# A change to a kernel

A Trainium2 kernel in raw Bass. Each change is traced through the code before it is run; then its result is given, and at the end why.

## The inputs

From the reference program:

~~~python
D_MODEL = 2048
BATCH = 1
SEQ = 256
DEPTH = 2
CHUNK = 64
Q_BLOCK = 128
EPS = 1e-6
M_HEADS = 4
M_DQK = 128
M_DV = 256
F_HEADS = 8
F_DH = 128
G_HEADS = 4
G_DK = 256
G_DV = 512
G_RANK = 16
G_TAU = 16.0
D_FF = 5632
CONV_W = 3
N_EVEN = (DEPTH + 1) // 2
N_ODD = DEPTH // 2
EVEN_SIZES = (M_HEADS * M_DQK, M_HEADS * M_DQK, M_HEADS * M_DV, M_HEADS * M_DV, 2 * M_HEADS,
              F_HEADS * F_DH, F_HEADS * F_DH, F_HEADS * F_DH, F_HEADS)
EVEN_IN = sum(EVEN_SIZES)
EVEN_OUT = M_HEADS * M_DV + F_HEADS * F_DH
ODD_SIZES = (G_HEADS * G_DK, G_HEADS * G_DK, G_HEADS * G_DV, G_HEADS * G_DV, G_RANK)
ODD_IN = sum(ODD_SIZES)
ODD_OUT = G_HEADS * G_DV
kernel_name = "hybrid_mlstm_fox_gla_convffn_block"
_drawn_inputs = setup_inputs
def setup_inputs(seed: int = 0) -> dict:
    key = jax.random.key(seed)
    ks = jax.random.split(key, 24)
    nrm = jax.random.normal
    d = D_MODEL
    x = nrm(ks[0], (BATCH, SEQ, d), jnp.float32)
    c = nrm(ks[1], (BATCH, d), jnp.float32)
    ada_w = nrm(ks[2], (DEPTH, d, 6 * d), jnp.float32) * (0.5 * d ** -0.5)
    ada_b = 0.02 * nrm(ks[3], (DEPTH, 6 * d), jnp.float32)
    norm_w = 1.0 + 0.05 * nrm(ks[4], (DEPTH, 4, d), jnp.float32)
    even_in_w = nrm(ks[5], (N_EVEN, d, EVEN_IN), jnp.float32) * d ** -0.5
    i_b = 0.1 * nrm(ks[6], (N_EVEN, M_HEADS), jnp.float32)
    f_b = jnp.linspace(3.0, 6.0, M_HEADS)[None, :] + 0.1 * nrm(ks[7], (N_EVEN, M_HEADS), jnp.float32)
    m_gate_b = jnp.concatenate([i_b, f_b], axis=-1)
    m_norm_w = 1.0 + 0.05 * nrm(ks[8], (N_EVEN, M_HEADS * M_DV), jnp.float32)
    fox_f_b = jnp.linspace(1.0, 4.0, F_HEADS)[None, :] + 0.1 * nrm(ks[9], (N_EVEN, F_HEADS), jnp.float32)
    even_out_w = nrm(ks[10], (N_EVEN, EVEN_OUT, d), jnp.float32) * EVEN_OUT ** -0.5
    odd_in_w = nrm(ks[11], (N_ODD, d, ODD_IN), jnp.float32) * d ** -0.5
    gla_a_w2 = nrm(ks[12], (N_ODD, G_RANK, G_HEADS * G_DK), jnp.float32) * G_RANK ** -0.5
    gla_a_b = 0.1 * nrm(ks[13], (N_ODD, G_HEADS * G_DK), jnp.float32)
    gla_norm_w = 1.0 + 0.05 * nrm(ks[14], (N_ODD, G_HEADS * G_DV), jnp.float32)
    odd_out_w = nrm(ks[15], (N_ODD, ODD_OUT, d), jnp.float32) * ODD_OUT ** -0.5
    ffn_in_w = nrm(ks[16], (DEPTH, d, 2 * D_FF), jnp.float32) * d ** -0.5
    ffn_conv_w = nrm(ks[17], (DEPTH, CONV_W, 1, 2 * D_FF), jnp.float32) * CONV_W ** -0.5
    ffn_conv_b = 0.02 * nrm(ks[18], (DEPTH, 2 * D_FF), jnp.float32)
    ffn_out_w = nrm(ks[19], (DEPTH, D_FF, d), jnp.float32) * D_FF ** -0.5
    return {"x": x, "c": c, "ada_w": ada_w, "ada_b": ada_b, "norm_w": norm_w,
            "even_in_w": even_in_w, "m_gate_b": m_gate_b, "m_norm_w": m_norm_w,
            "fox_f_b": fox_f_b, "even_out_w": even_out_w, "odd_in_w": odd_in_w,
            "gla_a_w2": gla_a_w2, "gla_a_b": gla_a_b, "gla_norm_w": gla_norm_w,
            "odd_out_w": odd_out_w, "ffn_in_w": ffn_in_w, "ffn_conv_w": ffn_conv_w,
            "ffn_conv_b": ffn_conv_b, "ffn_out_w": ffn_out_w}
def setup_inputs(seed=0):
    import zlib
    import numpy as np
    out = dict(_drawn_inputs(seed))
    spreads = {}
    factors = {'m_norm_w': 4.709, 'gla_a_b': 3.974, 'gla_norm_w': 3.87, 'ffn_conv_b': 3.638}
    for name, (base, spread) in spreads.items():
        noise = np.random.default_rng([zlib.crc32(name.encode()), seed]).standard_normal(out[name].shape)
        drawn = base * np.exp(spread * noise) if base else spread * noise
        out[name] = jnp.asarray(drawn.astype(out[name].dtype))
    for name, factor in factors.items():
        out[name] = (out[name] * factor).astype(out[name].dtype)
    return out
~~~

## The kernel

This version passes the check below. Parts that the changes do not touch are left out, as marked.

~~~python
from contextlib import ExitStack
import numpy as np
import concourse.bass as bass
from concourse import mybir
F32 = mybir.dt.float32
F32R = mybir.dt.float32r
U8 = mybir.dt.uint8
ALU = mybir.AluOpType
ACT = mybir.ActivationFunctionType
AX_X = mybir.AxisListType.X
P = 128
T = 256
TB = T // P
D = 2048
DK = D // P
EPS = 1e-6
LAYERS = 2
M_HEADS, M_DQK, M_DV = 4, 128, 256
F_HEADS, F_DH = 8, 128
G_HEADS, G_DK, G_DV, G_RANK, G_TAU = 4, 256, 512, 16, 16.0
D_FF = 5632
CONV_W = 3
GATES = 16
UNIT = DK * P
RAW_SLOTS, SPLIT_SLOTS = 4, 2
# ... lines 26 to 33 stand in the diff
class Phase:
    def __init__(self, kind, layer, bodies, units, ada, group=0, dest=0, side=None, side0=0):
        self.kind, self.layer, self.bodies, self.units, self.ada = kind, layer, bodies, units, ada
        self.group, self.dest, self.side, self.side0 = group, dest, side, side0
        self.per_body = sum(ada)
        self.k_units = len(range(0, FF_GROUPS[group], 4)) if kind == "ff_down" else 4
# ... lines 40 to 46 stand in the diff
        self.end = n + self.bodies * self.units
        self.a_end = a + self.bodies * self.per_body
        self.closes = self.per_body > 0 and self.a_end % PIECES == 0
        pairs += 2 * self.bodies if self.kind == "ff_up" else 0
        return self.end, t + self.bodies * self.tiles, self.a_end, pairs
    def token_unit(self, j):
        if self.kind == "mixed" and j < 8:
            return j % 2, tail(self)[0][j // 2], j < 2, j >= 6
        tile, g = divmod(j, self.k_units)
        return tile, g, g == 0, g == self.k_units - 1
    def straight(self, i):
        first = self.a0 + i * self.per_body
        return (i < self.head or i >= self.bodies - self.peel
                or any(a % PIECES in (0, PIECES - 1) for a in range(first, first + self.per_body)))
MQ, MK, MO, FQ, FK = 0, 4, 8, 16, 24
GQ, GK, GR = 0, 8, 16
# ... lines 63 to 74 stand in the diff
              Phase("ff_down", 0, 1, 12, (1, 2, 2, 1, 2, 2, 1, 2, 2, 1, 0, 0), 2),
              Phase("gates", 1, 1, 1, (0,)),
              Phase("columns", 1, 4, 4, (2,) * 4, dest=GQ, side="decay"),
# ... lines 78 to 84 left out
    for ph in phases:
        state = ph.place(*state)
        starts_gla = ph.side == "gla" and ph.side0 == 0
        ph.head = int(starts_gla or ph.sums or ph.norms or ph.kind in ("ff_up", "ff_down"))
# ... lines 89 to 95 left out
PHASES, UNITS = plan()
X_PIECES = ((0, 0, 1024), (0, 1024, 1024), (1, 0, 1024), (1, 1024, 512), (1, 1536, 512))
S_Y, S_X = 16, 24
# ... lines 99 to 104 stand in the diff
V_GNORM = V_MNORM + M_HEADS * M_DV // P
V_AB = V_GNORM + G_HEADS * G_DV // P
V_GATEB = V_AB + G_HEADS * G_DK // P
# ... lines 108 to 110 left out
V_END = V_CONV + LAYERS * FF_TILES * (CONV_W + 1)
V_AT = 32 * T
REGION = V_AT + TB * D
OWN = {("ff_up", None): 8, ("columns", "fox"): 6, ("values", "fox"): 12, ("columns", "mlstm"): 14,
       ("values", "gla"): 8, ("columns", "gla"): 8}
class Tally:
    def __init__(self, sem, start=0):
        self.sem, self.base, self.at, self.extra = sem, start, start, 0
    def tick(self, k=1):
        self.at = self.at + k
        self.extra += k
        return k
# ... lines 123 to 126 left out
        self.base, self.per, self.extra = self.at, per, 0
        self.at = self.at + i * per
    def leave(self, trips):
        assert self.extra == self.per, (self.extra, self.per)
        self.at = self.base + trips * self.per
def repeat(eng, ph, body):
    at = 0
    while at < ph.bodies:
# ... lines 135 to 137 left out
        ph.now = at
        if stop - at > 1:
            with eng.Fori(at, stop) as i:
                body(i)
            at = stop
        else:
            body(at)
# ... lines 145 to 151 stand in the diff
            return ctx.enter_context(nc.sbuf_tensor(name, shape, dt))
        def sem(name):
            return ctx.enter_context(nc.semaphore(name))
        def flat(ap):
            return ap.rearrange("p a t -> p (a t)")
        def split2(ap, b=TB):
            return ap.rearrange("p (b c) -> p b c", b=b)
        region_at = -(-nc.sbuf_base // 32) * 32
        region = sb("region", [P, REGION])
# ... lines 161 to 164 left out
        raw = sb("raw", [P, RAW_SLOTS, UNIT])
        hi = sb("hi", [P, SPLIT_SLOTS, UNIT], F32R)
        lo = sb("lo", [P, SPLIT_SLOTS, UNIT], F32R)
        piece = sb("piece", [P, ADA_SLOTS, PIECE])
        cond = sb("cond", [P, D])
        part = sb("part", [P, 2 * PIECES])
        vec = sb("vec", [P, V_END])
        mod = sb("mod", [P, SECTIONS, DK])
        alpha = sb("alpha", [P, DK])
        gamma = sb("gamma", [P, DK])
        ident = sb("ident", [P, P])
        ones = sb("ones", [P, T])
        causal = sb("causal", [P, TB, T])
        blocks = sb("blocks", [P, LEVELS, P], U8)
        gates = sb("gates", [GATES, T])
        extra = sb("extra", [P, 4 * T])
        stat = sb("stat", [P, 72])
        yf = flat(y[:, :, :])
        yt = split2(yf)
        values = split2(region[:, V_AT:REGION])
# ... lines 185 to 193 stand in the diff
        def row(k):
            return extra[0:GATES, (1 + k) * T:(2 + k) * T]
        def fox_part(k, a, b):
# ... lines 197 to 224 left out
        bank = [ctx.enter_context(nc.psum_tensor(f"bank{k}", [P, 512], F32)) for k in range(8)]
        s_raw = [sem(f"raw_ready{j}") for j in range(RAW_SLOTS)]
        s_hi = sem("hi_ready")
# ... lines 228 to 234 stand in the diff
        s_mod = sem("section_stored")
# ... lines 236 to 244 stand in the diff
        s_yg = sem("y_scaled_by_gamma")
        s_diag = sem("diagonal_ready")
        s_tp = sem("x_transposed")
        s_na = sem("normed_by_scalar")
        s_nv = sem("normed_by_vector")
        s_hh = sem("act_hi_ready")
        s_act = sem("act_ready")
# ... lines 252 to 256 left out
        s_alpha = sem("alpha_ready")
# ... lines 258 to 278 left out
        def unit(ph, i, j):
            return ph.n0 + i * ph.units + j
        def fox_pair(ph, i, j):
            return ph.side0 + (i if ph.units == 4 else j // 4), j % 4
# ... lines 283 to 314 stand in the diff
                    for j in range(ph.units):
                        n = unit(ph, i, j)
                        if not isinstance(n, int) or n + RAW_SLOTS + 1 < UNITS:
                            sp.wait_ge(s_lo, RAW_SLOTS + n + 2)
                            load_unit(n + RAW_SLOTS + 1, (ph.n0 + j + 1) % RAW_SLOTS)
                        if ph.a0 == PAUSE and ph.kind == "mixed" and j == 3:
                            sp.wait_ge(s["gla_stored"], G_HEADS)
                            for more in range(ADA_SLOTS):
# ... lines 323 to 332 stand in the diff
                    sp.dma_start(g_w2, w2_dram).then_inc(s["loaded_a_w2"], 16)
                straight = ph.per_body > 0 and ph.a_end in (PAUSE, SECTIONS * PIECES)
                kept, ph.peel = ph.peel, max(ph.peel, int(straight))
                repeat(sp, ph, body)
                ph.peel = kept
            for k, (tb, at, size) in enumerate(X_PIECES):
                sp.wait_ge(s_x, len(X_PIECES) * (2 * LAYERS - 1) + k + 1)
                sp.dma_start(out_dram[:, tb, at:at + size], x[:, tb, at:at + size]).then_inc(s_store, 16)
            sp.wait_ge(s_store, 16 * len(X_PIECES))
        @block.scalar
        def _(sc):
            def split(n, slot, raw_slot, uses):
                sc.wait_ge(s_raw[raw_slot], 16 * uses)
                sc.wait_ge(s_unit, n + 1)
                sc.activation(hi[:, slot, :], raw[:, raw_slot, :], ACT.Copy).then_inc(s_hi, 1)
            def split_next(ph, i, j):
                m = ph.n0 + j + 1
# ... lines 350 to 356 stand in the diff
                sc.activation(at_, at_, ACT.Sqrt, bias=bias, scale=scale).then_inc(s_root, 1)
            def token_root(at, size):
                root(stat[:, at:at + size], 1.0 / D, stat[:, S_EPS:S_EPS + 1])
            def square_x(q):
                for k, (tb, at, size) in enumerate(X_PIECES):
                    if q == 0:
                        sc.wait_ge(s_in["x"], 16)
                    else:
                        sc.wait_ge(s_x, len(X_PIECES) * (q - 1) + k + 1)
                    col = S_X + 3 * tb + k - 2 * tb
                    sc.activation(yt[:, tb, at:at + size], x[:, tb, at:at + size], ACT.Square,
                                  accum_out=stat[:, col:col + 1]).then_inc(s_xsq, 1)
                    if k == 1:
                        token_root(S_RHO, 1)
                token_root(S_RHO + 1, 1)
            def pre_norm(ph):
# ... lines 373 to 390 stand in the diff
                    high(p)
                scaled(4)
# ... lines 393 to 410 left out
            def gamma_row_dmas(ph, j):
                m = 2 * ph.layer + int(ph.kind == "ff_down")
                if j == 3:
                    sc.wait_ge(s_rows, m + 1)
                    sc.dma_start(row_dram.rearrange("a (k p) -> (a k) p", p=P), gamma_rows).then_inc(s_row_out, 16)
                if j == 5:
                    if ph.kind == "mixed":
                        sc.wait_ge(*((s["mlstm_stored"], 2 + M_HEADS) if ph.layer == 0 else (s["gla_stored"], G_HEADS)))
                    sc.wait_ge(s_row_out, 16 * (m + 1))
                    sc.dma_start(gamma_row, row_dram.broadcast_to([P, D])).then_inc(s_row, 16)
            def gate_ln():
                sc.wait_ge(s_evac, 2 + 1)
                sc.activation(gate_t1, gates[:, :], ACT.Abs).then_inc(s["gate_abs_exp"], 1)
                sc.wait_ge(s["gate_abs_exp"], 1)
                sc.activation(gate_t1, gate_t1, ACT.Exp, scale=-1.0).then_inc(s["gate_abs_exp"], 1)
                sc.wait_ge(s["gate_abs_exp"], 2)
                sc.activation(gate_t1, gate_t1, ACT.Ln, bias=1.0).then_inc(s["gate_log_ready"], 1)
# ... lines 428 to 430 left out
                return stat[:, c:c + 1]
            def before_split(ph, i, j):
# ... lines 433 to 438 stand in the diff
                                          scale=float(F_DH) ** -0.5).then_inc(s["fox_queries_staged"], 1)
                if ph.side == "mlstm" and j == 0:
                    sc.wait_ge(s["fox_stored"], 2 + F_HEADS)
                    sc.wait_ge(s["mlstm_stored"], 2 * (i + 1))
                    for k in range(2):
                        sc.activation(m_q(k), u_tile(MQ + 2 * i + k), ACT.Copy,
                                      scale=float(M_DQK) ** -0.5).then_inc(s["mlstm_queries_staged"], 1)
                if ph.side == "gla" and j == 0:
                    h = ph.side0 + i
                    if first_body(h):
                        sc.wait_ge(s_mac, PAUSE)
# ... lines 450 to 456 left out
            def exps(h, lv):
# ... lines 458 to 463 left out
                sc.activation(g_e[:, 0:T].rearrange("p (n c) -> p n c", c=b), halves(g_a, b, 1), ACT.Exp,
                              scale=1.0 / G_TAU)
                sc.activation(g_e[:, T:2 * T].rearrange("p (n c) -> p n c", c=b), halves(g_r, b, 0), ACT.Exp,
                              scale=1.0 / G_TAU).then_inc(s["gla_level_decays"], 1)
# ... lines 468 to 570 left out
            def gate_work(ph, j):
# ... lines 572 to 578 left out
                    gla_squares(G_HEADS)
                if ph.layer == 1 and j == 2:
# ... lines 581 to 588 stand in the diff
                sc.activation(gelu_g[:, slot, :], conv_g[:, slot, :], ACT.Gelu_apprx_tanh).then_inc(s_gelu, 1)
            def to_mid(ph, q, slot):
                sc.wait_ge(s_mul, ph.pairs + q + 3)
                sc.activation(flat(mid[:, bass.ds(q, 1), 0:T]), ff_m[:, slot, :], ACT.Copy).then_inc(s_mh, 1)
# ... lines 593 to 604 stand in the diff
                if ph.kind == "mixed":
                    gate_tail(ph)
# ... lines 607 to 633 left out
                if ph.sums:
                    square_y(ph, CHUNKS - 1)
                    token_root(S_R, TB)
# ... lines 637 to 642 stand in the diff
                    gp.wait_ge(s_in["blocks"], 16)
                    gp.tensor_copy(blocks[:, :, :].rearrange("p l t -> p (l t)"), extra[:, :])\
                      .then_inc(s["masks_ready"], 1)
                if ph.kind == "values" and ph.layer == 0 and ph.side is None:
                    gp.wait_ge(s_evac, 2 + ph.t0 + ph.tiles)
                    gp.wait_ge(s["gate_columns_ready"], 1)
                    with gp.Fori(0, F_HEADS // 2) as i:
                        gp.wait_ge(s["fox_attended"], 2 * (i + 1))
# ... lines 651 to 653 left out
                if ph.side == "mlstm":
                    gp.wait_ge(s_evac, 2 + ph.t0)
                    gp.wait_ge(s["fox_stored"], 2 + F_HEADS)
                    with gp.Fori(0, M_HEADS // 2) as i:
                        gp.wait_ge(s["mlstm_squares_summed"], 2 * (i + 1))
# ... lines 659 to 683 left out
        def _(ve):
            own = Tally(s_v)
            roots = Tally(s_root)
            def mine():
                ve.wait_ge(s_v, own.at)
            def split(n, slot, raw_slot):
                ve.wait_ge(s_hi, n + 1)
                ve.tensor_tensor(lo[:, slot, :], raw[:, raw_slot, :], hi[:, slot, :].bitcast(F32),
                                 ALU.subtract).then_inc(s_lo, 1)
            def split_next(ph, i, j):
                m = ph.n0 + j + 1
                if isinstance(i, int) and unit(ph, i, j) + 1 >= UNITS:
                    return
                split(unit(ph, i, j) + 1, m % SPLIT_SLOTS, m % RAW_SLOTS)
            def summed(src, half, at_):
                return ve.scalar_tensor_tensor(out=src, in0=src, scalar=1.0, in1=cond[:, half * PIECE:(half + 1) * PIECE],
                                               op0=ALU.mult, op1=ALU.mult, accum_out=part[:, bass.ds(at_, 1)])
            def close_section(sec):
                two = part[:, sec % 2 * PIECES:(sec % 2 + 1) * PIECES].rearrange("p (k two) -> p k two", two=2)
                ve.wait_ge(s_mac, (sec + 1) * PIECES)
                ve.tensor_tensor(mod[:, sec, :], two[:, :, 0], two[:, :, 1], ALU.add).then_inc(s_pair, 1)
                ve.wait_ge(s_pair, sec + 1)
                ve.tensor_tensor(mod[:, sec, :], mod[:, sec, :], vec[:, V_ADAB + sec * DK:V_ADAB + (sec + 1) * DK],
                                 ALU.add).then_inc(s_mod, 1)
# ... lines 708 to 712 left out
            def rooted(dst):
                ve.wait_ge(s_root, roots.step())
                ve.reciprocal(dst, dst).then_inc(s_v, own.tick())
                mine()
            def norm_weight(layer, part):
                scl = 6 * layer + 3 * part + 1
                w = V_NORM + (4 * layer + 2 * part) * DK
                ve.wait_ge(s_mod, scl + 1)
                ve.scalar_tensor_tensor(out=alpha[:, :], in0=mod[:, scl, :], scalar=1.0, in1=vec[:, w:w + DK],
                                        op0=ALU.add, op1=ALU.mult).then_inc(s_alpha, 1)
            def x_sum(q, tb):
                ve.wait_ge(s_xsq, len(X_PIECES) * q + (2, 5)[tb])
                ve.tensor_reduce(stat[:, S_RHO + tb:S_RHO + tb + 1], stat[:, S_X + 3 * tb:S_X + 3 * tb + 3], AX_X,
                                 ALU.add).then_inc(s_mean, 1)
            def x_diag(q, tb):
                rho = stat[:, S_RHO + tb:S_RHO + tb + 1]
                rooted(rho)
                ve.tensor_scalar(diag[:, tb, :], ident[:, :], rho, None, ALU.mult).then_inc(s_diag, 1)
            def pre_norm(ph):
# ... lines 732 to 747 stand in the diff
                    low(p)
                scaled(5)
# ... lines 750 to 754 left out
            def gate_weight(layer, part):
                w = V_NORM + (4 * layer + 2 * part + 1) * DK
                ve.wait_ge(s_mod, 6 * layer + 3 * part + 3)
                ve.tensor_tensor(gamma[:, :], mod[:, 6 * layer + 3 * part + 2, :], vec[:, w:w + DK],
                                 ALU.mult).then_inc(s_gamma, 1)
            def gamma_to_rows(ph):
                m = 2 * ph.layer + int(ph.kind == "ff_down")
                ve.wait_ge(s_gt, m + 1)
                ve.tensor_copy(gamma_rows, bank[4][0:DK, 0:P]).then_inc(s_rows, 1)
            def by_gamma(ph, chunk, first=0, last=TB):
                m = 2 * ph.layer + int(ph.kind == "ff_down")
                at = slice(chunk * 512, (chunk + 1) * 512)
# ... lines 767 to 1008 left out
            ve.memset(stat[:, S_X + 2:S_X + 3], 0.0)
            ve.memset(stat[:, S_EPS:S_EPS + 1], EPS).then_inc(s_v, own.tick())
# ... lines 1011 to 1046 stand in the diff
                    ve.wait_ge(s["gate_transposed"], 1)
                    ve.tensor_copy(stat[:, 32:32 + TB * GATES], bank[7][:, 0:TB * GATES])\
                      .then_inc(s["gate_columns_ready"], 1)
# ... lines 1050 to 1054 left out
                def body(i, ph=ph, late_gamma=late_gamma):
                    k = 0
                    def sum_piece(k):
                        a = ph.a0 + i * ph.per_body + k
# ... lines 1059 to 1068 stand in the diff
                            split_next(ph, i, j)
                        after_split(ph, i, j)
                        if ph.kind == "mixed" and first_body(i):
# ... lines 1072 to 1148 left out
                if ph.sums:
                    post_norm(ph, between)
                else:
# ... lines 1152 to 1161 stand in the diff
                    for _ in range(3):
                        pe.matmul(bank[7][:, 0:P], ident[:, :], ident[:, :], start=True, stop=True)
            def x_first_transposes(q):
# ... lines 1165 to 1181 stand in the diff
                    i_ = pe.transpose(dst[:, sb_ * T + tb * P:sb_ * T + (tb + 1) * P],
                                      src[:, tb, sb_ * P:(sb_ + 1) * P], ident[:, :])
                return i_
# ... lines 1185 to 1292 left out
                i_.then_inc(s["gla_squares_summed"], 1)
            pe.sem_inc(s_unit, SPLIT_SLOTS)
            pe.sem_inc(s["fox_attended"], 2)
# ... lines 1296 to 1306 stand in the diff
                if ph.side == "fox" and ph.side0 == 0:
                    pe.wait_ge(s["gate_rows_ready"], 1)
                    for tb in range(TB):
# ... lines 1310 to 1312 left out
                def columns(ph, i, j, slot):
                    pe.wait_ge(s_evac, ph.t0 + i * ph.tiles + j + 1)
                    dst = bank[2 * ((ph.t0 + j) % 2)][:, 0:T]
                    for at in range(DK):
                        kt = at
                        if first_body(i) and j == 0 and ph.norms and kt % 2 == 0:
# ... lines 1319 to 1325 stand in the diff
                        pe.matmul(dst, w_hi, act[:, kt, 0:T], start=at == 0, stop=False)
                        pe.matmul(dst, w_hi, act[:, kt, T:2 * T], start=False, stop=False)
                        i_ = pe.matmul(dst, w_lo, act[:, kt, 0:T], start=False, stop=at == DK - 1)
                    return i_
                def tokens(ph, i, j, slot):
                    tile, group, opens, closes = ph.token_unit(j)
                    tile_no = ph.t0 + tile
                    src = mid if ph.kind == "ff_down" else act
                    if opens:
                        pe.wait_ge(s_evac, ph.t0 + i * ph.tiles + tile + 1)
                    if ph.kind == "mixed" and first_body(i) and tile == 0:
                        pe.wait_ge(s["gated_lo_ready"], 4 * ph.layer + j // 2 + 1)
                    for q in range(4):
                        kt = 4 * group + q
                        if ph.kind == "ff_down" and first_body(i) and tile == 0:
                            pe.wait_ge(s_mid, ph.pairs - FF_GROUPS[ph.group] + kt + 1)
# ... lines 1342 to 1352 left out
                def body(i, ph=ph):
                    for j in range(ph.units):
                        slot = (ph.n0 + j) % SPLIT_SLOTS
# ... lines 1356 to 1375 left out
def kernel(x, c, ada_w, ada_b, norm_w, even_in_w, m_gate_b, m_norm_w, fox_f_b, even_out_w, odd_in_w, gla_a_w2,
# ... lines 1377 to 1379 left out
    (x, c, ada_w, ada_b, norm_w, even_in_w, m_gate_b, m_norm_w, fox_f_b, even_out_w, odd_in_w, gla_a_w2, gla_a_b,
     gla_norm_w, odd_out_w, ffn_in_w, ffn_conv_w, ffn_conv_b, ffn_out_w) = (
        np.asarray(v) for v in (x, c, ada_w, ada_b, norm_w, even_in_w, m_gate_b, m_norm_w, fox_f_b, even_out_w,
# ... lines 1383 to 1389 stand in the diff
    units = np.zeros((UNITS, P, UNIT), np.float32)
    n = 0
    for layer in range(LAYERS):
# ... lines 1393 to 1409 left out
        for i in range(mixer.bodies):
            for j in range(mixer.units):
                chunk, group = mixer.token_unit(j)[0:2]
# ... lines 1413 to 1430 left out
    vec = np.zeros((P, V_END), np.float32)
# ... lines 1432 to 1445 left out
    for tb in range(TB):
        causal[:, tb][tok[None, :] > (tok[tb * P:(tb + 1) * P])[:, None]] = NEG
    blocks = np.zeros((P, LEVELS, P), np.float32)
    a, b = np.arange(P)[:, None], np.arange(P)[None, :]
    blocks[:, 0][a == b] = 1
    for lv in range(1, LEVELS):
        size = 1 << (lv - 1)
# ... lines 1453 to 1458 stand in the diff
        "x_in": np.ascontiguousarray(x[0].reshape(TB, P, D).transpose(1, 0, 2)),
        "identity": np.eye(P, dtype=np.float32),
# ... lines 1461 to 1472 left out
~~~

## The check

Each version is built for the chip and then run in the instruction-level simulator with its race detector on. The run must end, and the outputs must be finite and agree with the reference within bounds. A version can fail by a data race, a semaphore race, a deadlock, NaN or inf, wrong values, a read of memory that it has not written, or a refusal by the build. The simulator fills memory that was never written with NaN and refuses most reads of bytes that still belong to an earlier tile.

## Change 1, to the kernel above

~~~diff
--- before.py
+++ after.py
@@ -26,8 +26,9 @@
 PIECE = 1024
 PIECES = D // P * (D // PIECE)
 SECTIONS = 6 * LAYERS
-ADA_SLOTS = 2
+ADA_SLOTS, EARLY_SLOTS = 2, 4
 HEAD_SLOTS = 8
+HEAD_USES = DK // RAW_SLOTS
 FF_GROUPS = (16, 16, 12)
 LEVELS = 8
 NEG = -1e30
@@ -40,7 +41,7 @@
         self.tokens = kind in ("values", "mixed", "ff_down")
         self.tiles = units // self.k_units if self.tokens else units
         self.sums = kind == "mixed" or (kind == "ff_down" and group == len(FF_GROUPS) - 1)
-        self.norms = kind == "gates" or (kind == "ff_up" and group == 0)
+        self.norms = (kind == "gates" and layer == 1) or (kind == "ff_up" and group == 0)
         self.peel = self.head = 0
     def place(self, n, t, a, pairs):
         self.n0, self.t0, self.a0, self.pairs = n, t, a, pairs
@@ -63,12 +64,11 @@
 def plan():
     no, down = (0,) * 4, (1, 2, 2, 1) * 4
     phases = [Phase("gates", 0, 1, 1, (0,)),
-              Phase("columns", 0, 4, 4, (2,) * 4, dest=FQ),
-              Phase("values", 0, 1, 8, (2, 1) * 4, dest=M_HEADS * M_DV),
-              Phase("columns", 0, 2, 4, (2,) * 4, dest=MQ, side="fox"),
-              Phase("values", 0, 1, 8, (2,) * 8, side="fox", side0=2),
-              Phase("columns", 0, 2, 4, (1,) * 4, dest=MO, side="mlstm"),
-              Phase("mixed", 0, 1, 16, (0, 0, 0, 0, 1, 1, 1, 1, 1, 2, 2, 1, 1, 1, 0, 0)),
+              Phase("values", 0, 1, 8, (2,) * 8, dest=M_HEADS * M_DV),
+              Phase("columns", 0, 2, 4, (3,) * 4, dest=MQ, side="fox"),
+              Phase("values", 0, 1, 8, (3, 2) * 4, side="fox", side0=2),
+              Phase("columns", 0, 2, 4, (2,) * 4, dest=MO, side="mlstm"),
+              Phase("mixed", 0, 1, 16, (0, 0, 0, 1, 1, 2, 2, 2, 2, 2, 2, 2, 2, 2, 0, 0)),
               Phase("ff_up", 0, 8, 4, (1,) * 4, 0), Phase("ff_down", 0, 1, 16, down, 0),
               Phase("ff_up", 0, 8, 4, (1,) * 4, 1), Phase("ff_down", 0, 1, 16, down, 1),
               Phase("ff_up", 0, 6, 4, (1,) * 4, 2),
@@ -99,6 +99,15 @@
 S_R, S_RHO, S_EPS, S_WARM = 64, 66, 68, 69
 CHUNKS = D // 512
 PAUSE = next(ph for ph in PHASES if ph.side == "gla").a0
+EARLY_END = next(ph for ph in PHASES if ph.side == "mlstm").a0
+assert (EARLY_END - 2 * PIECES) % EARLY_SLOTS == 0
+def piece_slot(ph, k):
+    a = ph.a0 - 2 * PIECES + k
+    if ph.a0 < EARLY_END:
+        assert ph.bodies == 1 or ph.per_body % EARLY_SLOTS == 0
+        return a % EARLY_SLOTS, a // EARLY_SLOTS, ph.per_body // EARLY_SLOTS
+    early = EARLY_END - 2 * PIECES
+    return ((a - early) % ADA_SLOTS, early // EARLY_SLOTS + (a - early) // ADA_SLOTS, ph.per_body // ADA_SLOTS)
 V_ADAB = 0
 V_NORM = V_ADAB + SECTIONS * DK
 V_MNORM = V_NORM + LAYERS * 4 * DK
@@ -145,7 +154,7 @@
             at += 1
 def first_body(i):
     return isinstance(i, int) and i == 0
-def program(nc, w_dram, ada_dram, c_dram, vec_dram, x_dram, ident_dram, causal_dram, blocks_dram, w2_dram, row_dram,
+def program(nc, w_dram, head_dram, ada_dram, c_dram, vec_dram, x_dram, ident_dram, causal_dram, blocks_dram, w2_dram, row_dram,
             out_dram):
     with ExitStack() as ctx:
         def sb(name, shape, dt=F32):
@@ -185,9 +194,11 @@
         conv_a, conv_g, gelu_g, ff_m = (split2(region[:, V_AT + k * 2 * T:V_AT + (k + 1) * 2 * T], 2)
                                         for k in range(4))
         diag = split2(region[:, V_AT:V_AT + T])
+        zeros = region[0:1, V_AT + 5 * T:V_AT + 7 * T]
         junk = region[:, V_AT + T:V_AT + 5 * T]
         gamma_rows = region[0:DK, V_AT + 7 * T:V_AT + 7 * T + P]
         gamma_row = region[:, V_AT + 8 * T:V_AT + 16 * T]
+        pieces = [piece[:, 0, :], piece[:, 1, :], yf[:, 0:PIECE], yf[:, PIECE:2 * PIECE]]
         gate_t1 = region[0:GATES, MO * T:(MO + 1) * T]
         gate_t2 = region[0:GATES, (MO + 1) * T:(MO + 2) * T]
         gate_rows = extra[0:GATES, 0:T]
@@ -228,7 +239,7 @@
         s_lo = sem("lo_ready")
         s_unit = sem("unit_done")
         s_evac = sem("tile_evacuated")
-        s_piece = [sem(f"piece_ready{j}") for j in range(ADA_SLOTS)]
+        s_piece = [sem(f"piece_ready{j}") for j in range(EARLY_SLOTS)]
         s_head = [sem(f"head_piece_ready{j}") for j in range(HEAD_SLOTS)]
         s_mac = sem("piece_summed")
         s_pair = sem("section_halves_added")
@@ -236,9 +247,20 @@
         s_in = {k: sem(f"loaded_{k}") for k in ("c", "vec", "x", "ident", "causal", "blocks")}
         s_cond = sem("cond_ready")
         s_ones = sem("ones_ready")
+        s_zeros = sem("zeros_ready")
         s_v = sem("vector_step")
         s_mean = sem("mean_square_ready")
         s_root = sem("root_ready")
+        s_xt = sem("head_transposed")
+        s_xta = sem("head_transposed_copied_by_scalar")
+        s_xtv = sem("head_transposed_copied_by_vector")
+        s_hmod = sem("head_modulation_ready")
+        s_hn = sem("head_normed")
+        s_hhi = sem("head_act_hi_ready")
+        s_hact = sem("head_act_ready")
+        s_slab = sem("head_unit_done")
+        s_hea = sem("head_evacuated_by_scalar")
+        s_hev = sem("head_evacuated_by_vector")
         s_xsq = sem("x_squares_summed")
         s_yt = sem("y_first_tokens_ready")
         s_ysq = sem("y_squares_summed")
@@ -283,32 +305,38 @@
         @block.sync
         def _(sp):
             sp.dma_start(cond[:, :], c_dram.broadcast_to([P, D])).then_inc(s_in["c"], 16)
-            def head_load(i, j):
-                src = ada_dram[bass.ds(i * HEAD_SLOTS + j, 1)].rearrange("a p n -> p (a n)")
-                sp.dma_start(region[:, j * PIECE:(j + 1) * PIECE], src).then_inc(s_head[j], 16)
-            for j in range(HEAD_SLOTS):
-                head_load(0, j)
-            sp.dma_start(vec[:, :], vec_dram).then_inc(s_in["vec"], 16)
             sp.dma_start(x[:, :, :], x_dram).then_inc(s_in["x"], 16)
             sp.dma_start(ident[:, :], ident_dram).then_inc(s_in["ident"], 16)
-            with sp.Fori(1, 2 * PIECES // HEAD_SLOTS) as i:
-                for j in range(HEAD_SLOTS):
-                    sp.wait_ge(s_mac, (i - 1) * HEAD_SLOTS + j + 1)
-                    head_load(i, j)
             def load_unit(n, slot):
                 src = w_dram[bass.ds(n, 1)].rearrange("a p n -> p (a n)")
                 sp.dma_start(raw[:, slot, :], src).then_inc(s_raw[slot], 16)
             def load_piece(a, slot):
                 src = ada_dram[bass.ds(a, 1)].rearrange("a p n -> p (a n)")
-                sp.dma_start(piece[:, slot, :], src).then_inc(s_piece[slot], 16)
-            for n in range(RAW_SLOTS):
-                load_unit(n, n)
+                sp.dma_start(pieces[slot], src).then_inc(s_piece[slot], 16)
+            for kt in range(DK):
+                for k in range(4):
+                    at, slot = 4 * kt + k, (4 * kt + k) % HEAD_SLOTS
+                    if at >= HEAD_SLOTS:
+                        sp.wait_ge(s_mac, at - HEAD_SLOTS + 1)
+                    src = ada_dram[PIECES * (1 - k // 2) + 2 * kt + k % 2]
+                    sp.dma_start(region[:, slot * PIECE:(slot + 1) * PIECE], src).then_inc(s_head[slot], 16)
+                if kt == 0:
+                    sp.dma_start(vec[:, :], vec_dram).then_inc(s_in["vec"], 16)
+                if kt >= RAW_SLOTS:
+                    sp.wait_ge(s_slab, kt - RAW_SLOTS + 1)
+                sp.dma_start(raw[:, kt % RAW_SLOTS, :], head_dram[kt]).then_inc(s_raw[kt % RAW_SLOTS], 16)
             for a in range(ADA_SLOTS):
                 load_piece(2 * PIECES + a, a)
             sp.dma_start(causal[:, :, :], causal_dram).then_inc(s_in["causal"], 16)
-            sp.dma_start(extra[:, :], blocks_dram).then_inc(s_in["blocks"], 16)
+            for n in range(RAW_SLOTS):
+                sp.wait_ge(s_slab, DK - RAW_SLOTS + n + 1)
+                load_unit(n, n)
+            sp.wait_ge(s_hact, DK)
+            for a in range(ADA_SLOTS, EARLY_SLOTS):
+                load_piece(2 * PIECES + a, a)
             sp.wait_ge(s_lo, RAW_SLOTS + 1)
             load_unit(RAW_SLOTS, 0)
+            sp.dma_start(extra[:, :], blocks_dram).then_inc(s_in["blocks"], 16)
             for ph in PHASES:
                 def body(i, ph=ph):
                     k = 0
@@ -323,10 +351,17 @@
                                 load_piece(PAUSE + more, more)
                         for _ in range(ph.ada[j]):
                             a = ph.a0 + i * ph.per_body + k
-                            if not isinstance(a, int) or not (a + ADA_SLOTS >= SECTIONS * PIECES
-                                                              or PAUSE <= a + ADA_SLOTS < PAUSE + ADA_SLOTS):
+                            if ph.a0 < EARLY_END:
+                                ahead = EARLY_SLOTS
+                                slot = piece_slot(ph, k)[0]
+                                wanted = not isinstance(a, int) or a + ahead < EARLY_END + ADA_SLOTS
+                            else:
+                                ahead, slot = ADA_SLOTS, k % ADA_SLOTS
+                                wanted = not isinstance(a, int) or not (a + ahead >= SECTIONS * PIECES
+                                                                        or PAUSE <= a + ahead < PAUSE + ADA_SLOTS)
+                            if wanted:
                                 sp.wait_ge(s_mac, a + 1)
-                                load_piece(a + ADA_SLOTS, k % ADA_SLOTS)
+                                load_piece(a + ahead, slot)
                             k += 1
                 if ph.kind == "gates" and ph.layer == 1:
                     sp.wait_ge(s["mlstm_stored"], 2 + M_HEADS)
@@ -350,7 +385,7 @@
                 if isinstance(i, int) and unit(ph, i, j) + 1 >= UNITS:
                     return
                 split(unit(ph, i, j) + 1, m % SPLIT_SLOTS, m % RAW_SLOTS,
-                      m // RAW_SLOTS + i * (ph.units // RAW_SLOTS) + 1)
+                      HEAD_USES + m // RAW_SLOTS + i * (ph.units // RAW_SLOTS) + 1)
             means = Tally(s_mean)
             def root(at_, scale=1.0, bias=0.0):
                 sc.wait_ge(s_mean, means.step())
@@ -373,18 +408,18 @@
                 q = 2 * ph.layer + int(ph.kind == "ff_up")
                 sh = 6 * ph.layer + 3 * int(ph.kind == "ff_up")
                 def scaled(p):
-                    sc.wait_ge(s_tp, 8 * q + p + 1)
+                    sc.wait_ge(s_tp, 8 * (q - 1) + p + 1)
                     for kt in (2 * p, 2 * p + 1):
                         i_ = sc.activation(y[:, kt, :], bank[4 + p % 4][:, (kt % 2) * T:(kt % 2 + 1) * T], ACT.Identity,
                                            bias=mod[:, sh, kt:kt + 1], scale=alpha[:, kt:kt + 1])
                     i_.then_inc(s_na, 1)
                 def high(p):
                     if p % 2 == 0:
-                        sc.wait_ge(s_na, 4 * q + p // 2 + 1)
+                        sc.wait_ge(s_na, 4 * (q - 1) + p // 2 + 1)
                     else:
-                        sc.wait_ge(s_nv, 4 * q + p // 2 + 1)
+                        sc.wait_ge(s_nv, 4 * (q - 1) + p // 2 + 1)
                     sc.activation(act[:, 2 * p:2 * p + 2, 0:T], y[:, 2 * p:2 * p + 2, :], ACT.Copy).then_inc(s_hh, 1)
-                sc.wait_ge(s_alpha, q + 1)
+                sc.wait_ge(s_alpha, q)
                 for p in (0, 2):
                     scaled(p)
                 for p in (0, 1):
@@ -433,6 +468,7 @@
                 if ph.side == "fox":
                     pair, r = fox_pair(ph, i, j)
                     if r == 0:
+                        sc.wait_ge(s_hea, 4)
                         sc.wait_ge(s["gate_columns_ready"], 1)
                         for k in range(2):
                             sc.activation(fox_q(k), u_tile(FQ + 2 * pair + k), ACT.Copy,
@@ -581,8 +617,30 @@
                     gla_root(G_HEADS)
                 if ph.layer == 1 and j == 4:
                     gated_to_act(ph, 3)
-            sc.wait_ge(s_in["c"], 16)
-            sc.activation(cond[:, :], cond[:, :], ACT.Silu).then_inc(s_cond, 1)
+            def head():
+                sc.wait_ge(s_in["c"], 16)
+                sc.activation(cond[:, :], cond[:, :], ACT.Silu).then_inc(s_cond, 1)
+                square_x(0)
+                for b in range(0, 8, 2):
+                    sc.wait_ge(s_xt, b + 1)
+                    sc.activation(y[:, 2 * b:2 * b + 2, :], split2(bank[b][:, :]), ACT.Copy).then_inc(s_xta, 1)
+                for kt in range(DK):
+                    b = kt // 2
+                    if b % 2 == 0:
+                        sc.wait_ge(s_xta, b // 2 + 1)
+                    else:
+                        sc.wait_ge(s_xtv, b // 2 + 1)
+                    sc.wait_ge(s_hmod, kt + 1)
+                    sc.activation(y[:, kt, :], y[:, kt, :], ACT.Identity, bias=mod[:, 0, kt:kt + 1],
+                                  scale=alpha[:, kt:kt + 1]).then_inc(s_hn, 1)
+                    sc.wait_ge(s_hn, kt + 1)
+                    sc.activation(act[:, kt, 0:T], y[:, kt, :], ACT.Copy).then_inc(s_hhi, 1)
+                split(0, 0, 0, HEAD_USES + 1)
+                sc.wait_ge(s_slab, DK)
+                for b in range(0, 8, 2):
+                    at = (FQ + 2 * b) * T
+                    sc.activation(region[:, at:at + 2 * T], bank[b][:, :], ACT.Copy).then_inc(s_hea, 1)
+            head()
             def gelu(ph, q, slot):
                 sc.wait_ge(s_evac, 2 + ph.t0 + 2 * q + 2)
                 sc.wait_ge(s_mul, ph.pairs + q + 1)
@@ -593,12 +651,8 @@
             for ph in PHASES:
                 if ph.norms:
                     q = 2 * ph.layer + int(ph.kind == "ff_up")
-                    if q > 0:
-                        split_next(ph, 0, 0)
+                    split_next(ph, 0, 0)
                     square_x(q)
-                    if q == 0:
-                        split(0, 0, 0, 1)
-                        split_next(ph, 0, 0)
                     pre_norm(ph)
                 if ph.kind == "values" and ph.layer == 0 and ph.side is None:
                     gate_ln()
@@ -637,6 +691,7 @@
         @block.gpsimd
         def _(gp):
             gp.memset(ones[:, :], 1.0).then_inc(s_ones, 1)
+            gp.memset(zeros, 0.0).then_inc(s_zeros, 1)
             gp.sem_inc(s_mul, 2)
             for ph in PHASES:
                 if ph is PHASES[0]:
@@ -732,16 +787,16 @@
                 q = 2 * ph.layer + int(ph.kind == "ff_up")
                 sh = 6 * ph.layer + 3 * int(ph.kind == "ff_up")
                 def scaled(p):
-                    ve.wait_ge(s_tp, 8 * q + p + 1)
+                    ve.wait_ge(s_tp, 8 * (q - 1) + p + 1)
                     for kt in (2 * p, 2 * p + 1):
                         i_ = ve.tensor_scalar(y[:, kt, :], bank[4 + p % 4][:, (kt % 2) * T:(kt % 2 + 1) * T],
                                               alpha[:, kt:kt + 1], mod[:, sh, kt:kt + 1], ALU.mult, ALU.add)
                     i_.then_inc(s_nv, 1)
                 def low(p):
-                    ve.wait_ge(s_hh, 8 * q + p + 1)
+                    ve.wait_ge(s_hh, 8 * (q - 1) + p + 1)
                     ve.tensor_tensor(act[:, 2 * p:2 * p + 2, T:2 * T], y[:, 2 * p:2 * p + 2, :],
                                      act[:, 2 * p:2 * p + 2, 0:T].bitcast(F32), ALU.subtract).then_inc(s_act, 1)
-                ve.wait_ge(s_alpha, q + 1)
+                ve.wait_ge(s_alpha, q)
                 for p in (1, 3):
                     scaled(p)
                 for p in (0, 1):
@@ -1011,36 +1066,59 @@
             mine()
             ve.sem_inc(s_lo, RAW_SLOTS)
             ve.sem_inc(s_evac, 2)
+            ve.sem_inc(s_pair, 2)
+            ve.sem_inc(s_mod, 2)
             ve.sem_inc(s["fox_stored"], 2)
             ve.sem_inc(s["mlstm_stored"], 2)
-            ve.wait_ge(s_cond, 1)
-            for sec in range(2):
-                trips = PIECES // HEAD_SLOTS
-                def eight_pieces(i, sec=sec, trips=trips):
-                    for j in range(HEAD_SLOTS):
-                        ve.wait_ge(s_head[j], 16 * (i + sec * trips + 1))
-                        summed(region[:, j * PIECE:(j + 1) * PIECE], j % 2, (i + sec * trips) * HEAD_SLOTS + j)\
+            def head_modulation(kt):
+                ve.wait_ge(s_mac, 4 * kt + 4)
+                for sec in (1, 0):
+                    two = part[:, sec * PIECES + 2 * kt:sec * PIECES + 2 * kt + 2]
+                    i_ = ve.scalar_tensor_tensor(out=mod[:, sec, kt:kt + 1], in0=two[:, 0:1], scalar=two[:, 1:2],
+                                                 in1=vec[:, V_ADAB + sec * DK + kt:V_ADAB + sec * DK + kt + 1],
+                                                 op0=ALU.add, op1=ALU.add)
+                i_.then_inc(s_v, own.tick())
+                mine()
+                ve.scalar_tensor_tensor(out=alpha[:, kt:kt + 1], in0=mod[:, 1, kt:kt + 1], scalar=1.0,
+                                        in1=vec[:, V_NORM + kt:V_NORM + kt + 1], op0=ALU.add,
+                                        op1=ALU.mult).then_inc(s_hmod, 1)
+            def head_low(kt):
+                ve.wait_ge(s_hhi, kt + 1)
+                ve.tensor_tensor(act[:, kt, T:2 * T], y[:, kt, :], act[:, kt, 0:T].bitcast(F32),
+                                 ALU.subtract).then_inc(s_hact, 1)
+            def head():
+                ve.wait_ge(s_in["ident"], 16)
+                for tb in range(TB):
+                    x_sum(0, tb)
+                    x_diag(0, tb)
+                ve.wait_ge(s_cond, 1)
+                for kt in range(DK):
+                    for k in range(4):
+                        at, slot = 4 * kt + k, (4 * kt + k) % HEAD_SLOTS
+                        sec = 1 - k // 2
+                        ve.wait_ge(s_head[slot], 16 * (at // HEAD_SLOTS + 1))
+                        summed(region[:, slot * PIECE:(slot + 1) * PIECE], k % 2, sec * PIECES + 2 * kt + k % 2)\
                           .then_inc(s_mac, 1)
-                eight_pieces(0)
-                if sec > 0:
-                    ve.wait_ge(s_in["ident"], 16)
-                    x_sum(0, 0)
-                    x_diag(0, 0)
-                    x_sum(0, 1)
-                    x_diag(0, 1)
-                    ve.wait_ge(s_in["vec"], 16)
-                    close_section(0)
-                with ve.Fori(1, trips) as i:
-                    eight_pieces(i)
-            split(0, 0, 0)
-            split_next(PHASES[0], 0, 0)
-            close_section(1)
-            norm_weight(0, 0)
+                    if kt == 0:
+                        ve.wait_ge(s_in["vec"], 16)
+                    head_modulation(kt)
+                    if kt == 0:
+                        for b in range(1, 8, 2):
+                            ve.wait_ge(s_xt, b + 1)
+                            ve.tensor_copy(y[:, 2 * b:2 * b + 2, :], split2(bank[b][:, :])).then_inc(s_xtv, 1)
+                    else:
+                        head_low(kt - 1)
+                head_low(DK - 1)
+                split(0, 0, 0)
+                ve.wait_ge(s_slab, DK)
+                for b in range(1, 8, 2):
+                    at = (FQ + 2 * b) * T
+                    ve.tensor_copy(region[:, at:at + 2 * T], bank[b][:, :]).then_inc(s_hev, 1)
+            head()
             for ph in PHASES:
                 if ph.norms:
                     pre_norm(ph)
-                    if ph is not PHASES[0]:
-                        split_next(ph, 0, 0)
+                    split_next(ph, 0, 0)
                 if ph.kind == "values" and ph.layer == 0 and ph.side is None:
                     gate_rows_ready()
                 if ph.side == "fox" and ph.side0 == 0:
@@ -1059,10 +1137,10 @@
                         first = isinstance(a, int) and a % PIECES == 0
                         if first and (k > 0 or ph.side == "mlstm" or not first_body(i)):
                             close_section(a // PIECES - 1)
-                        ve.wait_ge(s_piece[k % ADA_SLOTS],
-                                   16 * ((ph.a0 - 2 * PIECES + k) // ADA_SLOTS + i * (ph.per_body // ADA_SLOTS) + 1))
+                        slot, use, per_body = piece_slot(ph, k)
+                        ve.wait_ge(s_piece[slot], 16 * (use + i * per_body + 1))
                         start_ = (ph.a0 + ph.now * ph.per_body + k) % (2 * PIECES) - ph.now * ph.per_body
-                        summed(piece[:, k % ADA_SLOTS, :], k % 2, start_ + i * ph.per_body).then_inc(s_mac, 1)
+                        summed(pieces[slot], k % 2, start_ + i * ph.per_body).then_inc(s_mac, 1)
                     for j in range(ph.units):
                         before_split(ph, i, j)
                         if not (ph.norms and first_body(i) and j == 0):
@@ -1152,10 +1230,32 @@
                     between()
         @block.tensor
         def _(pe):
-            def x_block(p, kt, tb):
+            def x_block(to, kt, tb):
                 at = (kt % 2) * T + tb * P
-                return pe.matmul(bank[4 + p % 4][:, at:at + P], x[:, tb, kt * P:(kt + 1) * P], diag[:, tb, :],
-                                 start=True, stop=True)
+                return pe.matmul(to[:, at:at + P], x[:, tb, kt * P:(kt + 1) * P], diag[:, tb, :], start=True, stop=True)
+            def head():
+                for tb in range(TB):
+                    pe.wait_ge(s_diag, tb + 1)
+                for kt in range(DK):
+                    for tb in range(TB):
+                        i_ = x_block(bank[kt // 2], kt, tb)
+                    if kt % 2 == 1:
+                        i_.then_inc(s_xt, 1)
+                pe.wait_ge(s_xta, 4)
+                pe.wait_ge(s_xtv, 4)
+                pe.wait_ge(s_zeros, 1)
+                for b in range(8):
+                    pe.matmul(bank[b][:, :], ones[0:1, 0:P], zeros, start=True, stop=False)
+                for kt in range(DK):
+                    pe.wait_ge(s_raw[kt % RAW_SLOTS], 16 * (kt // RAW_SLOTS + 1))
+                    pe.wait_ge(s_hn, kt + 1)
+                    for c in range(DK):
+                        i_ = pe.matmul(bank[c // 2][:, (c % 2) * T:(c % 2 + 1) * T],
+                                       raw[:, kt % RAW_SLOTS, c * P:(c + 1) * P], y[:, kt, :],
+                                       start=False, stop=kt == DK - 1 and c % 2 == 1)
+                    i_.then_inc(s_slab, 1)
+                pe.wait_ge(s_hact, DK)
+                pe.wait_ge(s_hea, 1)
             def keep_busy(q):
                 for k in range(4):
                     pe.wait_ge(s_x, len(X_PIECES) * (q - 1) + k + 1)
@@ -1165,17 +1265,17 @@
                 for tb in range(TB):
                     pe.wait_ge(s_diag, TB * q + tb + 1)
                     for kt in range(DK // 2):
-                        i_ = x_block(kt // 2, kt, tb)
+                        i_ = x_block(bank[4 + kt // 2], kt, tb)
                         if tb == TB - 1 and kt % 2 == 1:
                             i_.then_inc(s_tp, 1)
             def x_transposes(q, p):
                 if p % 2 == 0:
-                    pe.wait_ge(s_na, 4 * q + (p - 4) // 2 + 1)
+                    pe.wait_ge(s_na, 4 * (q - 1) + (p - 4) // 2 + 1)
                 else:
-                    pe.wait_ge(s_nv, 4 * q + (p - 4) // 2 + 1)
+                    pe.wait_ge(s_nv, 4 * (q - 1) + (p - 4) // 2 + 1)
                 for kt in (2 * p, 2 * p + 1):
                     for tb in range(TB):
-                        i_ = x_block(p, kt, tb)
+                        i_ = x_block(bank[4 + p % 4], kt, tb)
                 i_.then_inc(s_tp, 1)
             def transposes(dst, src):
                 for tb, sb_ in ((0, 0), (1, 0), (1, 1)):
@@ -1296,11 +1396,14 @@
             pe.sem_inc(s["mlstm_squares_summed"], 2)
             pe.wait_ge(s_ones, 1)
             pe.wait_ge(s_in["ident"], 16)
+            head()
             for ph in PHASES:
+                if ph is PHASES[1]:
+                    pe.wait_ge(s_hea, 4)
+                    pe.wait_ge(s_hev, 4)
                 if ph.norms:
                     q = 2 * ph.layer + int(ph.kind == "ff_up")
-                    if q > 0:
-                        keep_busy(q)
+                    keep_busy(q)
                     x_first_transposes(q)
                     for p in (4, 5):
                         x_transposes(q, p)
@@ -1319,7 +1422,7 @@
                             q = 2 * ph.layer + int(ph.kind == "ff_up")
                             if kt in (2, 4):
                                 x_transposes(q, 5 + kt // 2)
-                            pe.wait_ge(s_act, 8 * q + kt // 2 + 1)
+                            pe.wait_ge(s_act, 8 * (q - 1) + kt // 2 + 1)
                         if ph.side == "gla" and at == DK // 2:
                             gla_midway(ph, i, j)
                         w_hi, w_lo = hi[:, slot, kt * P:(kt + 1) * P], lo[:, slot, kt * P:(kt + 1) * P]
@@ -1383,7 +1486,7 @@
                                 odd_in_w, gla_a_w2, gla_a_b, gla_norm_w, odd_out_w, ffn_in_w, ffn_conv_w,
                                 ffn_conv_b, ffn_out_w))
     even, odd = even_in_w[0], odd_in_w[0]
-    parts = [[("gates", (3072, 3080), (6152, 6160)), ("columns", (3080, 4104), (4104, 5128)), ("values", (5128, 6152)),
+    parts = [[("gates", (3072, 3080), (6152, 6160)), ("values", (5128, 6152)),
               ("columns", (0, 512), (512, 1024)), ("values", (1024, 2048)), ("columns", (2048, 3072))],
              [("gates", (6144, 6160)), ("columns", (0, 1024), (1024, 2048)), ("values", (2048, 4096)),
               ("columns", (4096, 6144))]]
@@ -1453,6 +1556,7 @@
         blocks[:, lv][(a // size % 2 == 0) & (b // size == a // size + 1)] = 1
     arrays = {
         "w_units": units,
+        "head_units": np.ascontiguousarray(even[:, 3080:5128].reshape(DK, P, D)),
         "ada_pieces": np.ascontiguousarray(ada),
         "c_row": np.ascontiguousarray(c),
         "vectors": vec,
~~~

### Trace

1. The diff, hunk by hunk.
   - Constants: `EARLY_SLOTS = 4` and `HEAD_USES = 16 // 4 = 4`. `norms` becomes false for the layer 0 gates.
   - Plan: the FQ/FK columns phase goes (16 units, 16 tiles) and the ada counts move. `piece_slot` is added.
   - `head_dram`, `zeros`, `pieces` (two slots in `piece`, two in `yf[:, 0:2048]`) and new head semaphores are added.
   - Sync: slabs go through `raw`, ada pieces for sections 1 and 0 are interleaved, and `extra` loads later.
   - Scalar, Vector, Tensor: `head()` is added, and waits change from `q` to `q - 1`.
   - Host: `head_units` is added and the FQ/FK entry leaves `parts`.

2. Plan totals. Layer 0 pieces start at 64. Values adds 16 (80), columns 2*12 (104), values 20 (124), mlstm 16 (140), mixed 2 + 18 = 20 (160). The old plan gave 32+12+16+16+8+12 = 96, also 160. Sixteen units and sixteen tiles leave, so `n0 % 4` and `t0 % 2` keep their values.

3. Do the early slots count correctly? `EARLY_END = 124` and 60 % 4 = 0. Piece 64 has slot 0, use 0, wait 16. Piece 92 (body 1 of columns) has slot 0, base use 4 plus 3, wait 128; slot 0 took 64, 68, ..., 92, eight loads. Piece 120 is the fifteenth load. At a=120 and 121 sync loads 124 and 125 into slots 0 and 1; a=122 and 123 load nothing. Piece 124 waits 16*(15+1), the sixteenth load. Then a=124 loads 126 into slot 0, which is use 16. Each reload follows `sp.wait_ge(s_mac, a + 1)`. This closes.

4. Are sections closed once each? `s_pair` and `s_mod` start at 2. At a=64, k=0 in a first body with side None, so nothing closes. At a=96 (92+4, body 1, unrolled because it holds 95 and 96) section 2 closes with `s_pair` reaching 3. At 128 (124+4, mlstm body 0) section 3 closes. Section 4 ends at 160, where `closes` holds as before. `part` indices follow a mod 64, and head sums use `sec * PIECES + 2 * kt + k % 2`, matching `PIECES * (1 - k // 2) + 2 * kt + k % 2` on the load.

5. Head loads, for deadlock. For kt=4, pieces 16..19 wait `s_mac` 9..12, then slab 4 waits `s_slab` 1. Slab 0 needs `s_hn` 1, hence `s_hmod` 1 and pieces 0..3, issued already. At kt=15 the slab waits 12, which needs mod 11 and pieces to 47. Vector copies odd banks at kt=0, after `head_modulation(0)`, and Scalar first needs them at kt=2. Its `head_low(kt - 1)` waits for `s_hhi` kt, which needs the `s_hmod` kt already given. No cycle appears.

6. `y` in the head. `square_x(0)` writes `yt` as scratch; the copies from banks wait on `s_xt`, behind `s_diag` 2, behind both square sums. Scalar rewrites `y[:, kt, :]` after `s_xta` or `s_xtv` and `s_hmod`. Tensor and the high copy wait for `s_hn`; the low part waits for `s_hhi`. Could pieces 66 and 67 overwrite `y` too soon? Sync has waited `s_slab` 16 (12+3+1) and `s_hact` 16. All readers are finished.

7. Modulation hazards. `two[:, 1:2]` is a pointer scalar from a fresh accumulator output; `ve.wait_ge(s_mac, 4 * kt + 4)` covers that case, where the Trainium skill ("VectorE: DVE Perf Modes") says the drain alone does not. `mine()` precedes the alpha instruction that reads `mod[:, 1, kt]`. `vec` is waited for at kt=0.

8. PSUM accumulation. Each bank holds two column tiles across sixteen slabs. Would a start flag on one half harm the other? The code first writes the whole bank with `ones[0:1, 0:P]` by `zeros`, start=True, 512 columns, and every later matmul has start=False. Per the Trainium skill ("PSUM — Partial Sum Buffer"), that sets the bits on all columns, so both halves add onto zero. The zero matmuls wait `s_xta` 4 and `s_xtv` 4, so no bank is still being read. K=1 operands share partition 0, and N=512 fills one bank. The stop flag only on odd c has no effect on the bits.

9. Region overlap. Head pieces occupy columns 0..8191; `diag` is 8192..8447, `zeros` 9472..9983. Evacuation writes (16+2b)*256, from 4096 to 8191, which are slots 4..7. It waits `s_slab` 16, implying `s_mac` 64. Tile FQ+c lands in half c%2 of bank c//2, and host columns 3080..5127 give eight FQ then eight FK tiles. `zeros` is behind `s_zeros`.

10. Who orders the evacuated tiles? Scalar reads FQ+2*pair+k; pairs 1 and 3 come from Vector, yet it waits `s_hea` 4, its own. The next wait, `gate_columns_ready`, is raised by a Vector instruction issued after the `s_hev` copies on a strict FIFO, so it covers them. Tensor waits `s_hea` 4 and `s_hev` 4 before `PHASES[1]`. The gates tile has `s_hea` 1 behind it, enough for bank 0, where tile 0 falls by the `columns` formula; the dispatch is left out.

11. `raw` handover. Slab 12+n leaves slot n at `s_slab` 13+n, which sync awaits before `load_unit(n, n)`. Slot loads then number five, and Scalar waits 16*(4+0+1). Vector's split waits `s_hi`. Unit 4 waits `s_lo` 5, raised by the head split of unit 0. `extra` loads after that and its user waits `s_in["blocks"]`. No earlier unit split depends on the masks, so moving the DMA adds no cycle.

12. Counters shifted by one norm: `s_alpha`, `s_tp`, `s_na`, `s_nv`, `s_hh`, `s_act` have no q=0 increments now, since the head uses its own names. Every printed wait uses q-1, or q for alpha. `s_diag`, `s_xsq` and `s_mean` still run in the head, and `s_diag` and `s_xsq` keep q. Phase 0 no longer skips `split_next` in the Vector body, so unit 1 is still split once. The Scalar counterpart is left out.

13. Does fox work touch `yf[:, 0:2048]` while pieces 66..123 live there? The view definitions and much of the fox code are left out. Early slots end exactly where mlstm begins, and the mixed evacuation into `y` comes later. Nothing printed shows a collision.

14. Forecast: the counts, handovers and bank accumulation all agree, so a pass is expected. The riskiest new access is piece DMA into `yf`, closed at its start by `sp.wait_ge(s_hact, DK)` and the `s_slab` wait of 16; its later neighbours rest on lines left out.

Verdict before the run: it passes the check (chance of passing: 77 in 100).

### Result

The version passed the check. It also gave the right result on a Trainium2 chip.

## Why change 1 passed

A near version deadlocked:

~~~text
DeadlockException: Deadlock detected!
simulate(): machine quiescent with 33 timeline(s) still parked — deadlock:
  core 0 I-1804: parked on SemWait { wait: SyncWait { sync_type: semaphore, id: 180, ant_name: Some("fox_transposed"), wait_mode: sem_ge_imm, wait_value: Some(3), wait_reg: None }, receive_overhead_ns: 8 }
  core 0 I-19772: parked on SemWait { wait: SyncWait { sync_type: semaphore, id: 182, ant_name: Some("fox_attended"), wait_mode: sem_ge_reg, wait_value: None, wait_reg: Some("Pool_tmp_3761") }, receive_overhead_ns: 8 }
[cut]
~~~

From that version to this one:

~~~diff
--- before.py
+++ after.py
@@ -1067,4 +1067,6 @@
             ve.sem_inc(s_lo, RAW_SLOTS)
             ve.sem_inc(s_evac, 2)
+            ve.sem_inc(s_pair, 2)
+            ve.sem_inc(s_mod, 2)
             ve.sem_inc(s["fox_stored"], 2)
             ve.sem_inc(s["mlstm_stored"], 2)
~~~

The easiest break is in the section counters. The old head closed sections 0 and 1 with `close_section`, and each close raised `s_pair` and `s_mod` by one. The new `head_modulation` writes `mod` columns directly and raises only `s_v` and `s_hmod`. Section 2 is the first that `close_section` still handles. It waits `ve.wait_ge(s_pair, sec + 1)`, value 3, straight after its own single increment.

`ve.sem_inc(s_pair, 2)` supplies the missing two, so the wait meets 3. `ve.sem_inc(s_mod, 2)` does the same for `norm_weight` and `gate_weight`, which wait on absolute section numbers.

The near version lacks exactly these two lines. By the code, Vector would park at its section 2 close with `s_pair` at 1, in the columns phase with side fox. The printed message names only `fox_transposed` at 3 and `fox_attended`, both from fox work; no printed line shows a wait on `section_halves_added`, the name of `s_pair`, so that wait would have to stand in the cut part. Likely these are followers of the parked Vector queue. The rule, that an absolute wait must count every earlier increment, comes from the code.

The trace in hindsight. Step 4 decided it: `s_pair` and `s_mod` start at 2 and the section 2 close brings `s_pair` to 3. It gave no word to what happens without the start values, but its count is right. Step 5 says slab 15 "needs mod 11"; the slab waits `s_slab` 12, so slabs 0 to 11, thus `s_hmod` 12 and pieces to 47, which agrees. Steps 10, 12 and 13 rested partly on left-out lines: the gates dispatch, Scalar's unit 1 split, and the fox work's use of `y`. The pass settles these for the simulator, and the right result on the chip agrees.

To carry over. When a change replaces code that raised a semaphore by section number, recount the first remaining wait on that semaphore and find the line that supplies the increments taken away.
